# A change to a kernel

A Trainium2 kernel in raw Bass. Each change is traced through the code before it is run; then its result is given, and at the end why.

## The inputs

From the reference program:

~~~python
D_MODEL = 1024
BATCH = 1
SEQ = 1024
DEPTH = 1
MIX_WIDTH = D_MODEL
RWKV_WIDTH = MIX_WIDTH // 2
RWKV_HEAD_DIM = 64
RWKV_HEADS = RWKV_WIDTH // RWKV_HEAD_DIM
RWKV_DECAY_LORA = 64
RWKV_AAA_LORA = 64
RWKV_GATE_LORA = 128
RWKV_GN_EPS = 64e-5
GLA_WIDTH = MIX_WIDTH - RWKV_WIDTH
GLA_HEADS = 4
GLA_DV = GLA_WIDTH // GLA_HEADS
GLA_DK = GLA_DV // 2
GLA_KEY_WIDTH = GLA_HEADS * GLA_DK
GLA_GATE_LORA = 16
GLA_GATE_TEMP = 16.0
GLA_CHUNK = 64
CONV_WIDTH = 3
PLE_DIM = 256
D_FF = -(-8 * D_MODEL // (3 * 256)) * 256
NORM_EPS = 1e-6
RWKV_SPLITS = (RWKV_WIDTH, 2 * RWKV_WIDTH, 3 * RWKV_WIDTH,
               3 * RWKV_WIDTH + 2 * RWKV_DECAY_LORA,
               3 * RWKV_WIDTH + 2 * RWKV_DECAY_LORA + RWKV_AAA_LORA)
RWKV_IN_WIDTH = RWKV_SPLITS[-1] + RWKV_GATE_LORA
GLA_SPLITS = (2 * GLA_KEY_WIDTH + GLA_WIDTH, 2 * GLA_KEY_WIDTH + 2 * GLA_WIDTH)
GLA_IN_WIDTH = GLA_SPLITS[-1] + 2 * GLA_GATE_LORA
IN_WIDTH = RWKV_IN_WIDTH + GLA_IN_WIDTH
CHUNK = 64
def setup_inputs(seed=0):
    out = dict(first_inputs(seed))
    for name, value in second_inputs(seed + 1).items():
        if name != "x":
            out[name + "_2"] = value
    return out
def setup_inputs(seed=0):
    import zlib
    import numpy as np
    out = dict(_drawn_inputs(seed))
    spreads = {}
    factors = {'rwkv_ln_b': 5.726,
     'gla_a_up': 2.943,
     'ple_gate_b': 8.0,
     'ada_b_2': 3.321,
     'norm_gains_2': 7.216}
    for name, (base, spread) in spreads.items():
        noise = np.random.default_rng([zlib.crc32(name.encode()), seed]).standard_normal(out[name].shape)
        drawn = base * np.exp(spread * noise) if base else spread * noise
        out[name] = __import__('jax').numpy.asarray(drawn.astype(out[name].dtype))
    for name, factor in factors.items():
        out[name] = (out[name] * factor).astype(out[name].dtype)
    return out
~~~

## The kernel

This version passes the check below. Parts that the changes do not touch are left out, as marked.

~~~python
from contextlib import ExitStack
import numpy as np
import concourse.bass as bass
from concourse import mybir
P = 128
T = 1024
D = 1024
KD = D // P
HALF = 512
FF = 2816
NF = FF // P
HEAD_PAIRS = 4
BLK = 128
NBLK = T // BLK
CH = 64
# ... lines 16 to 84 left out
    def sem(self, name):
        self.sems.append(self.nc.alloc_semaphore(name=name))
        return self.sems[-1]
# ... lines 88 to 91 left out
def cst(core, name, n=0):
    a = CONST[name] + n
    return core.const[:, a * P:(a + 1) * P] if a < N_STAY else core.rows[:, (a - N_STAY) * P:(a - N_STAY + 1) * P]
# ... lines 95 to 102 left out
class Marks:
    def __init__(self, sem, names):
        self.sem, self.names, self.next = sem, names, 0
    def begin(self, engine):
        engine.sem_inc(self.sem, 1)
    def before(self, turn):
        return self.sem, turn * len(self.names) + 1
# ... lines 110 to 113 left out
    def by(self, name, turn=0):
        return self.sem, turn * len(self.names) + (self.names.index(name) + 2)
# ... lines 116 to 118 left out
def vec(core, name, n=0):
# ... lines 120 to 157 left out
    def __init__(self, core, ctx, name, weights, first=0):
        self.core, self.name, self.weights, self.first, self.kt = core, name, weights, first, weights.shape[2] // P
# ... lines 160 to 173 left out
def dense(core, name, w, act_hi, act_lo, segments, act_epilogue, dve_epilogue=None, pool_epilogue=None,
# ... lines 175 to 179 left out
    with ExitStack() as ctx:
        acc = ctx.enter_context(nc.psum_tensor(f"{name}_acc", [P, 2, T], F32))
        filled, drained, other_loaded = (core.sem(f"{name}_{x}") for x in ("filled", "drained", "other_loaded"))
        block = ctx.enter_context(nc.Block())
# ... lines 184 to 231 left out
        def _(pe):
            def body(m, r, kind):
# ... lines 234 to 237 left out
                for k in range(kt):
                    for part, x in ((w_hi, act_hi), (w_hi, act_lo), (w_lo, act_hi)):
                        for h in range(2):
                            mm = pe.matmul(acc[:, slot, h * HALF:(h + 1) * HALF], part[:, slot, k],
# ... lines 242 to 248 left out
def joint(core, name, y, y_gain, h, gain, shift, hi, lo, store=None, load=None, ahead=None,
# ... lines 250 to 254 left out
    with ExitStack() as ctx:
        sq = ctx.enter_context(nc.sbuf_tensor(f"{name}_sq", [P, slots, HALF], F32))
        tmp = ctx.enter_context(nc.sbuf_tensor(f"{name}_tmp", [P, slots, HALF], F32))
        root = ctx.enter_context(nc.sbuf_tensor(f"{name}_root", [P, len(groups), n_blocks], F32))
        sums = ctx.enter_context(nc.psum_tensor(f"{name}_sums", [P, len(groups), HALF], F32))
        rs = ctx.enter_context(nc.psum_tensor(f"{name}_rs", [P, len(groups), HALF], F32))
# ... lines 261 to 267 left out
        block = ctx.enter_context(nc.Block())
# ... lines 269 to 314 left out
        def _(pe):
            count = 0
            for n in range(len(groups)):
                for m in range(KD):
                    pe.wait_ge(sq_ready, count + 1)
                    for b in range(n_blocks):
                        mm = pe.matmul(sums[:, n, b * P:(b + 1) * P], sq[:, count % slots, b * P:(b + 1) * P],
# ... lines 322 to 326 left out
                for b in range(n_blocks):
                    mm = pe.matmul(rs[:, n, b * P:(b + 1) * P], root[:, n, b:b + 1].to_broadcast([P, P]),
# ... lines 329 to 397 left out
class Modulation:
    def __init__(self, core, ctx, name, dram_ada, c, mod, first, per_step, n_part=6):
        sb = lambda n, shape: ctx.enter_context(core.nc.sbuf_tensor(f"{name}_{n}", shape, F32))
        self.core, self.dram_ada, self.c, self.mod, self.first = core, dram_ada, c, mod, first
        self.ada, self.part = sb("ada", [P, 2, KD, P]), sb("ada_part", [P, n_part, P])
        self.sums = ctx.enter_context(core.nc.psum_tensor(f"{name}_mod", [P, 3 * KD], F32))
        self.loaded = [core.sem(f"{name}_ada_loaded{s}") for s in range(2)]
        self.added, self.used, self.taken, self.scaled = (core.sem(f"{name}_ada_{s}") for s in ("added", "used", "taken", "scaled"))
# ... lines 406 to 437 left out
def gla_project(core, w, xn_hi, xn_lo, z, away, dram_ada, c, mod, dram_const, dram_a_up):
    nc = core.nc
    two = range(2)
    n_tiles = NZG
    with ExitStack() as ctx:
        def sb(name, shape):
            return ctx.enter_context(nc.sbuf_tensor(f"gp_{name}", shape, F32))
# ... lines 445 to 449 left out
        acc = ctx.enter_context(nc.psum_tensor("gp_acc", [P, 2, T], F32))
        side = ctx.enter_context(nc.psum_tensor("gp_side", [P, 3, HALF], F32))
        lora, sums = z[:, 12], z[:, 12:16]
        sem = lambda name: core.sem(f"gp_{name}")
# ... lines 454 to 459 left out
        block = ctx.enter_context(nc.Block())
# ... lines 461 to 619 left out
def gla_mix(core, dram_const, z, y, w):
# ... lines 621 to 624 left out
    two, heads = range(2), range(4)
    with ExitStack() as ctx:
        def sb(name, shape):
            return ctx.enter_context(nc.sbuf_tensor(f"gm_{name}", shape, F32))
# ... lines 629 to 649 left out
        loaded, zeroed, y_taken = core.sem("gm_loaded"), core.sem("gm_zeroed"), core.sem("gm_y_taken")
# ... lines 651 to 664 left out
        block = ctx.enter_context(nc.Block())
        def at(d, j):
            return j if d == 0 else NBLK - 1 - j
        def tokens(d, j):
            return slice(at(d, j) * BLK, at(d, j) * BLK + BLK)
# ... lines 670 to 741 left out
        def _(pe):
            pe_made.begin(pe)
            pe_out.begin(pe)
            def mm(out, lhs, moving, start=True):
                return pe.matmul(out, lhs, moving, start=start, stop=True, skip_group_check=True)
# ... lines 747 to 770 left out
            def scores(j, n):
                pe.wait_ge(*dve_made.by(f"qk{n}", j))
                q, k = (lambda rows, i, own, a=a: ring[rows, slot(j, n), a, i, own] for a in two)
                if n in low_levels:
                    if j:
                        pe.wait_ge(*dve_made.by("masked", j - 1))
                    ins = low_scores(n, q, k)
                else:
                    s = LEVELS[n]
                    if n == 5 and j:
                        pe.wait_ge(*act_high.by("high", j - 1))
                    for i in two:
                        for b in range(BLK // s):
                            keys, queries = (slice(c * s, c * s + s) for c in (b, b ^ 1))
                            for par in two:
                                rows = slice(64 * par, 64 * par + 64)
                                ins = mm(high_of[keys, par, i, queries], k(rows, i, keys), q(rows, i, queries))
                ins.then_inc(*pe_made(f"score{n}"))
# ... lines 789 to 801 left out
            def from_states(j):
                pe.wait_ge(*(dve_made.by("state", j - 1) if j else (zeroed, 1)))
                if j:
                    pe.wait_ge(y_taken, j)
# ... lines 806 to 846 left out
        def _(dve):
# ... lines 848 to 851 left out
            def level_diff(j, n):
# ... lines 853 to 856 left out
                if j * len(LEVELS) + n >= n_ring:
                    before, level = ring_user(j, n)
                    dve.wait_ge(*pe_made.by(f"score{level}", before))
# ... lines 860 to 870 left out
            def state_factors(j, d):
                dve.wait_ge(*act_made.by(f"to_end{d}", j))
                x = qk_s[:, j % 2, d].rearrange("p a i t -> p (a i) t")
                dve.tensor_tensor(x, x, z[:, 0:4, tokens(d, j)], ALU.mult).then_inc(*dve_made(f"qk_s{d}"))
            def level_factors(j, n):
                dve.wait_ge(*act_made.by(f"exp{n}", j))
                x = ring[:, slot(j, n)].rearrange("p a i t -> p (a i) t")
                dve.tensor_tensor(x, x, z[:, 0:4, tokens(0, j)], ALU.mult).then_inc(*dve_made(f"qk{n}"))
# ... lines 879 to 901 left out
            def add_outputs(j):
                dve.wait_ge(*pe_out.by("out", j))
                dve.wait_ge(y_taken, j)
                for d in two:
                    out = y_of[:, :, :, tokens(d, j)]
                    ins = dve.tensor_tensor(out, out, ps_o[:, :, d], ALU.add)
                ins.then_inc(y_taken, 1)
            for j in range(NBLK):
# ... lines 910 to 915 left out
                for n in levels:
# ... lines 917 to 919 left out
                    if n == 3 and j > NBLK // 2:
                        add_outputs(j - 1)
                    if n == 4:
# ... lines 923 to 928 stand in the diff
    with ExitStack() as ctx:
        def sb(name, shape):
            return ctx.enter_context(nc.sbuf_tensor(f"rp_{name}", shape, F32))
        edge = sb("edge", [P, 2, T + 2])
        share = sb("share", [P, 2, NZR])
        ka_rest = sb("ka_rest", [P, HEAD_PAIRS])
# ... lines 935 to 937 left out
        rate = sb("rate", [P, T])
        modulation = Modulation(core, ctx, "rp", dram_ada, c, mod, 3 * KD, (2, 2, 2, 2, 2, 2, 2, 2, 2, 1, 2, 1, 2), 4)
        k_factor = sb("k_factor", [P, T])
        acc = ctx.enter_context(nc.psum_tensor("rp_acc", [P, 2, T], F32))
        side = ctx.enter_context(nc.psum_tensor("rp_side", [P, 3, HALF], F32))
        gla_squares, gla_scale = [z[:, m] for m in range(4)], z[:, 14]
        cum = [[z[:, n + d] for d in two] for n in (0, 2, 8, 10)]
# ... lines 945 to 951 stand in the diff
        tanh_ready, rates_copied, squared, unit_made = (sem(x) for x in ("tanh_ready", "rates_copied", "squared", "unit_made"))
        act_took, dve_took, kk_scaled, kk_rooted = sem("act_took"), sem("dve_took"), sem("kk_scaled"), sem("kk_rooted")
        cum_ready, kk_ready, b_ready, factor_ready, k_ready = (
            sem(f"{x}_ready") for x in ("cum", "kk", "b", "factor", "k"))
        cum_kept, kk_kept, b_kept = ([sem(f"{x}{i}_kept") for i in pairs] for x in ("cum", "kk", "b"))
        block = ctx.enter_context(nc.Block())
# ... lines 958 to 963 left out
        hooks = {(1, 1): both_halves("gla_sum"),
# ... lines 965 to 969 left out
                 (8, 1): both_halves("rate", 0),
                 (9, 0): spread_units("kk_spread", 0, 0), (9, 1): spread_units("kk_spread", 0, 1),
                 (10, 0): both_halves("rate", 1), (10, 1): both_halves("rate", 2),
# ... lines 973 to 978 left out
        def taken(*unit):
            n = units.index(unit) + 1
            own = unit[0] in by_act
            return act_took if own else dve_took, sum((u[0] in by_act) == own for u in units[:n])
        def bank(*unit):
# ... lines 984 to 989 left out
        def _(sp):
# ... lines 991 to 993 left out
            def keep_cum(i):
                for d in two:
                    sp.wait_ge(cum_ready, i * 2 + d + 1)
                    sp.dma_start(row(i, 3 * d), cum[i][d]).then_inc(cum_kept[i], 16)
            def keep_kk(i):
                sp.wait_ge(kk_ready, i + 1)
                sp.dma_start(row(i, 1), kk[i]).then_inc(kk_kept[i], 16)
            def keep_b(i):
                sp.wait_ge(b_ready, i + 1)
                sp.dma_start(row(i, 2), b[i]).then_inc(b_kept[i], 16)
# ... lines 1004 to 1012 left out
            for s in range(NZR):
                if s + 3 < NZR:
                    load_weights(s + 3)
                if s == 3:
                    sp.wait_ge(mixed, 2)
                    sp.dma_start(z[64:128, 13, HALF:T], z[0:64, 13, HALF:T]).then_inc(rates_copied, 16)
                if s in (3, 4, 7, 9):
                    keep_cum((3, 4, 7, 9).index(s))
                if s in (10, 12):
                    keep_kk(s - 10)
                    keep_kk(s - 9)
# ... lines 1024 to 1029 stand in the diff
                sp.wait_ge(b_kept[i], 16)
        @block.scalar
        def _(act):
            def weights_hi(s):
# ... lines 1034 to 1036 left out
                if s == 0:
                    for k in range(0, KD, 2):
                        act.copy(w.w_hi[:, 0, k:k + 2], w.raw[:, 0, k:k + 2]).then_inc(first_hi, 1)
                    act.wait_ge(first_hi, KD // 2)
                    act.sem_inc(w.hi_ready, 1)
                else:
                    act.copy(w.w_hi_of(s), w.raw[:, s % 2]).then_inc(w.hi_ready, 1)
            def drain(s):
# ... lines 1045 to 1047 left out
                act.activation(edge[:, s % 2, 1:T + 1], acc[:, s % 2], ACT.Identity, scale=share[:, 1, ORDER[s]:ORDER[s] + 1]
# ... lines 1049 to 1061 left out
            def removal_rate(i):
# ... lines 1063 to 1065 left out
                for hf in two:
                    act.wait_ge(*made("rate", i, hf))
                    act.activation(half(rate, hf), bank("rate", i, hf), ACT.Sigmoid, bias=vec(core, "a0", i)
                                   ).then_inc(act_took, 1)
                act.wait_ge(*taken("rate", i, 1))
# ... lines 1071 to 1074 left out
            def square(i):
                act.wait_ge(mixed, i + 3)
                if i in (1, 2):
                    act.wait_ge(cum_kept[0], 32)
# ... lines 1079 to 1083 left out
            for s in range(NZR):
# ... lines 1085 to 1115 left out
                if s == 8:
                    decay_rates(3, 1)
                if s == 10:
                    removal_rate(1)
# ... lines 1120 to 1125 stand in the diff
                dve.wait_ge(w.hi_ready, s + 1)
                dve.tensor_tensor(w.lo_of(s), w.raw[:, s % 2], w.w_hi_of(s).bitcast(F32), ALU.subtract).then_inc(w.lo_ready, 1)
            def mix(s):
                out = z[:, PLACE[ORDER[s]]]
# ... lines 1130 to 1132 left out
            def scale_gla(m, hf):
                dve.wait_ge(*made("gla_spread", m, hf))
                y = half(y_gla[:, m], hf)
                dve.scalar_tensor_tensor(y, y, vec(core, "gla_norm"), bank("gla_spread", m, hf), ALU.mult, ALU.mult
                                         ).then_inc(dve_took, 1)
            def gate_gla(m):
                dve.wait_ge(*taken("gla_spread", m, 1))
                dve.tensor_tensor(y_gla[:, m], y_gla[:, m], z[:, 8 + m], ALU.mult).then_inc(gla_gated, 1)
            def accumulate(i):
                for d in two:
                    dve.wait_ge(*taken("decay", i, d, 1))
                    x = cum[i][d] if d == 0 else cum[i][d][:, ::-1]
                    mask = keep[:, 0:T] if d == 0 else keep[:, T:0:-1]
                    dve.tensor_tensor_scan(x, mask, x, 0.0, ALU.mult, ALU.add).then_inc(cum_ready, 1)
            def removal_keys(i, hf):
                dve.wait_ge(*made("kk_spread", i, hf))
                if i == 1:
                    dve.wait_ge(cum_kept[2], 32)
                if i == 2:
                    dve.wait_ge(kk_kept[0], 16)
                    dve.wait_ge(b_ready, 1)
                if i == 3:
                    dve.wait_ge(cum_kept[3], 32)
                dve.scalar_tensor_tensor(half(kk[i], hf), half(z[:, 4 + i], hf), vec(core, "k_k", i), bank("kk_spread", i, hf),
                                         ALU.mult, ALU.mult).then_inc(dve_took, 1)
            def both_removal_keys(i):
                for n in (i, i + 1):
                    dve.wait_ge(*taken("kk_spread", n, 1))
                    dve.sem_inc(kk_ready, 1)
            def removal(i):
                dve.wait_ge(kk_ready, i + 1)
                dve.wait_ge(*taken("rate", i, 1))
                if i:
                    dve.wait_ge(*((cum_kept[3], 32) if i == 1 else (b_kept[i - 1], 16)))
                else:
                    dve.wait_ge(cum_kept[2], 32)
                dve.scalar_tensor_tensor(b[i], kk[i], -1.0, rate[:, :], ALU.mult, ALU.mult).then_inc(b_ready, 1)
# ... lines 1170 to 1178 left out
            for s in range(NZR):
# ... lines 1180 to 1202 left out
                if s == 3:
                    dve.wait_ge(*taken("gla_sum", 1))
# ... lines 1205 to 1210 left out
                if s == 7:
                    for hf in two:
                        dve.wait_ge(*made("norm", hf))
                        dve.tensor_scalar(half(kk_scale, hf), bank("norm", hf), 1e-24, None, ALU.max).then_inc(dve_took, 1)
                        dve.wait_ge(*taken("norm", hf))
                        dve.sem_inc(kk_scaled, 1)
# ... lines 1217 to 1224 left out
        def _(pool):
            def around(s):
# ... lines 1227 to 1230 left out
                if place in (2, 3):
                    pool.wait_ge(cum_kept[1], 32)
                if place == 8:
                    pool.wait_ge(kk_kept[1], 16)
                    pool.wait_ge(b_ready, 2)
                if place == 9:
                    pool.wait_ge(b_kept[0], 16)
                if place == 10:
                    pool.wait_ge(kk_kept[3], 16)
                    pool.wait_ge(b_ready, 4)
                if place == 11:
                    pool.wait_ge(b_kept[3], 16)
                x = edge[:, s % 2]
                pool.tensor_tensor(z[:, place], x[:, 0:T], x[:, 2:T + 2], ALU.add).then_inc(summed, 1)
# ... lines 1245 to 1257 left out
        def _(pe):
# ... lines 1259 to 1313 left out
            def first_tile():
                for k in range(KD):
                    pe.wait_ge(first_hi, k // 2 + 1)
# ... lines 1317 to 1371 left out
def rwkv_mix(core, dram_const, z, mod, gains, prepared):
    nc = core.nc
    levels = range(1, 6)
    n_groups, n_turns = 2, NBLK
    heads = two = range(2)
    chunks = [slice(0, CH), slice(CH, P)]
    with ExitStack() as ctx:
        def sb(name, shape):
            return ctx.enter_context(nc.sbuf_tensor(f"rw_{name}", shape, F32))
        masks = sb("masks", [P, 1 + 2 + 1 + 10, P])
        eye = masks[:, 0, 0:CH]
        both_scores = masks[:, 1:3]
# ... lines 1384 to 1392 stand in the diff
        beta = sb("beta", [P, 2, 2, BLK])
        queried = sb("queried", [P, 2, 2, 2, 2, BLK])
        alpha, rho = queried[:, :, :, :, 0], queried[:, :, :, :, 1]
        beta_end = sb("beta_end", [P, 2, 2, BLK])
        kappa_end = sb("kappa_end", [P, 2, 2, BLK])
        decay = sb("decay", [P, 3, 2, 2, 2])
        beta_tok = sb("beta_tok", [P, 2, 2, 2, BLK])
        kappa_tok = sb("kappa_tok", [P, 2, 2, 2, BLK])
        v_tok = sb("v_tok", [P, 2, 2, 2, BLK])
# ... lines 1402 to 1413 left out
        state_kept = sb("state_kept", [P, 2, 2, CH])
        ps = ctx.enter_context(nc.psum_tensor("rw_ps", [P, 8, 512], F32))
        F0, LX, LT, R0, Y0 = 0, 2, 3, 4, 6
# ... lines 1417 to 1423 stand in the diff
            s = 2 ** n
            first, to_next = (s, 4 * CH - s) if transposed else (0, 4 * CH + s)
            return bass.AP(tensor=a.tensor, offset=a.offset + first,
                           ap=[a.ap[0], [to_next, 2], [2 * s, 4 * CH // (2 * s)], [1, s]])
        def joined_one(a, n, half):
            return a.rearrange("p (b two s) -> p b two s", two=2, s=2 ** n)[:, :, half]
        def compact(bank, first, n):
            return ps[:, bank, first:first + 4 * CH].rearrange("p (d k s) -> p d k s", d=2, s=2 ** n)
# ... lines 1432 to 1441 stand in the diff
            return slice(h * CH, (h + 1) * CH)
        def upto(d):
            return e_rho[:, d, :, :, 1:CH + 1] if d == 0 else e_rho[:, d, :, :, 0:CH]
        def before(d):
            return e_rho[:, d, :, :, 0:CH] if d == 0 else e_rho[:, d, :, :, 1:CH + 1]
# ... lines 1447 to 1454 left out
        def token_banks(n):
            return ps[:, F0:F0 + 2, n * 4 * CH:(n + 1) * 4 * CH].rearrange("p h (a t) -> p h a t", t=CH)
        def by_step(a, m):
            return a[:, ::-1] if m else a[:, :]
        act_exp = Marks(core.sem("rw_act_exp"), ["e_rho", "e_beta", "decay"])
        act_front = Marks(core.sem("rw_act_front"), ["beta_tok", "kappa_tok", "v_tok", "nv"])
        pool_front = Marks(core.sem("rw_pool_front"), ["beta", "kappa", "alpha", "rho", "beta_end", "kappa_end",
                                                       "mp_eye", "xt0"])
        dve_front = Marks(core.sem("rw_dve_front"), ["beta0", "beta1", "kappa0", "kappa1", "x"])
        pe_front = Marks(core.sem("rw_pe_front"), ["beta0", "beta1", "kappa0", "kappa1", "beta_tok", "kappa_tok",
# ... lines 1465 to 1475 left out
        def cum_of(t, d):
            return fed[t // 2 % 2][:, t % 2, d, 4 * d:4 * d + 2]
        def kk_of(t, d):
            return fed[t // 2 % 2][:, t % 2, d, 2 - 2 * d:4 - 2 * d]
        def b_of(t, d):
            return fed[t // 2 % 2][:, t % 2, d, 4 - 2 * d:6 - 2 * d]
# ... lines 1482 to 1485 left out
        def _(sp):
            def feed(t):
                if t >= 4:
                    sp.wait_ge(*pool_front.by("rho", t - 4))
                g, j = divmod(t, n_turns)
                for d in two:
                    sp.dma_start(fed[t // 2 % 2][:, t % 2, d], prepared[:, g, 2 * d:2 * d + 6, tokens(d, j)]
# ... lines 1493 to 1500 stand in the diff
                feed(t)
        @blk.scalar
        def _(act):
# ... lines 1504 to 1510 stand in the diff
                for d in range(2):
                    ins = act.activation(upto(d), by_chunk(cum_of(t, d)), ACT.Exp, scale=-DECAY)
                ins.then_inc(*act_exp("e_rho"))
                if t:
                    act.wait_ge(*pe_front.by("kappa1", t - 1))
                    act.wait_ge(*pool_front.by("kappa_end", t - 1))
                for d in range(2):
                    ins = act.activation(e_beta[:, d], cum_of(t, d), ACT.Exp, scale=DECAY)
                ins.then_inc(*act_exp("e_beta"))
                act.wait_ge(*act_exp.by("e_rho", t))
                if t >= 3:
                    act.wait_ge(*pool_made.by("kept1", t - 3))
                act.copy(decay[:, t % 3, 0], e_rho[:, 0, :, :, CH])
                act.copy(decay[:, t % 3, 1], e_rho[:, 1, :, :, 0]).then_inc(*act_exp("decay"))
            def beta_out(t, par):
                act.wait_ge(*pe_front.by("beta_tok", t))
                act.copy(by_head(beta_tok[:, par]), token_banks(0)).then_inc(*act_front("beta_tok"))
            def kappa_out(t, par):
                act.wait_ge(*pe_front.by("kappa_tok", t))
                act.copy(by_head(kappa_tok[:, par]), token_banks(1)).then_inc(*act_front("kappa_tok"))
            def v_out(t, par):
                act.wait_ge(*pe_front.by("v_tok", t))
                act.copy(by_head(v_tok[:, par]), token_banks(0)).then_inc(*act_front("v_tok"))
            def nv_out(t, last_read):
                act.wait_ge(*pe_front.by("nv", t))
                if last_read is not None:
                    act.wait_ge(*last_read)
                act.copy(flat(nv), ps[:, F0 + 1]).then_inc(*act_front("nv"))
# ... lines 1539 to 1544 left out
            def turn(g, j, t, par, ahead):
# ... lines 1546 to 1562 left out
                if j < n_turns // 2:
                    act.wait_ge(*pe_made.by("y1", t))
                    if g and j == 0:
                        act.wait_ge(y_taken, t)
                    for d in two:
                        ins = act.copy(by_chunk(y[:, :, tokens(d, j)]).rearrange("p q c t -> p c q t"), y_psum(d))
                    ins.then_inc(y_taken, 1)
            turns(turn)
        @blk.gpsimd
        def _(pool):
# ... lines 1573 to 1575 left out
            pool.memset(e_rho[:, 1, :, :, CH:CH + 1], 1.0).then_inc(cleared, 1)
            eyes = eye.rearrange("p (a t) -> p a t", a=1)
            def factors(g, j, t):
                pool.wait_ge(*act_exp.by("e_beta", t))
                if t:
                    pool.wait_ge(*pe_front.by("kappa1", t - 1))
                    pool.wait_ge(*pool_front.by("beta_end", t - 1))
                for d in two:
                    ins = pool.tensor_tensor(beta[:, d], b_of(t, d), e_beta[:, d], ALU.mult)
                ins.then_inc(*pool_front("beta"))
                pool.wait_ge(*pool_front.by("beta", t))
                for d in two:
                    ins = pool.tensor_tensor(kappa[:, d], z[:, 4 + 2 * g:6 + 2 * g, tokens(d, j)], e_beta[:, d], ALU.mult)
                ins.then_inc(*pool_front("kappa"))
            def queries(g, j, t, par):
                pool.wait_ge(*act_exp.by("e_rho", t))
                pool.wait_ge(cleared, 1)
                if t >= 2:
                    pool.wait_ge(*pe_made.by("ya1", t - 2))
                for d in two:
                    ins = pool.tensor_tensor(by_chunk(alpha[:, par, d]), by_chunk(kk_of(t, d)), before(d), ALU.mult)
                ins.then_inc(*pool_front("alpha"))
                for d in two:
                    ins = pool.tensor_tensor(by_chunk(rho[:, par, d]), by_chunk(z[:, 2 * g:2 * g + 2, tokens(d, j)]), upto(d),
                                             ALU.mult)
                ins.then_inc(*pool_front("rho"))
            def ends(t):
                last = decay[:, t % 3].rearrange("p d q (c a) -> p (d q c) a", a=1).to_broadcast([P, 8, CH])
                pool.wait_ge(*act_exp.by("decay", t))
                if t:
                    pool.wait_ge(*pe_front.by("kappa_tok", t - 1))
                pool.wait_ge(*pool_front.by("kappa", t))
                for name, src, dst in (("beta_end", beta, beta_end), ("kappa_end", kappa, kappa_end)):
                    pool.tensor_tensor(dst[:, :].rearrange("p d q (c t) -> p (d q c) t", c=2),
                                       src[:, :].rearrange("p d q (c t) -> p (d q c) t", c=2), last, ALU.mult
                                       ).then_inc(*pool_front(name))
            def kept(t, m, state_made):
                pool.wait_ge(*state_made)
                pool.wait_ge(*act_exp.by("decay", t))
                pool.tensor_tensor(state_kept[:, :], state[:, :], decay_of(t, m), ALU.mult).then_inc(*pool_made(f"kept{m}"))
            def first_inverse(t, par):
                whole_mp = mp[:, par].rearrange("p d h q t -> p (d h q) t")
                pool.wait_ge(*dve_front.by("beta1", t))
                pool.tensor_tensor(whole_mp, whole_mp, eyes.to_broadcast([P, 8, CH]), ALU.add).then_inc(*pool_front("mp_eye"))
                pool.wait_ge(*pool_front.by("mp_eye", t))
                if t:
                    pool.wait_ge(*pe_made.by("xx1", t - 1))
                pool.tensor_tensor(xt0[:, :].rearrange("p d h q t -> p d (h q) t"),
                                   mp[:, par].rearrange("p d h q t -> p d (h q) t"),
# ... lines 1625 to 1631 stand in the diff
            factors(0, 1, 1)
            def turn(g, j, t, par, ahead):
                if ahead:
                    queries(*divmod(t + 1, n_turns), t + 1, 1 - par)
# ... lines 1636 to 1644 left out
        def _(pe):
            for made in (pe_front, pe_made):
                made.begin(pe)
            def mm(out, lhs, moving, start=True):
                return pe.matmul(out, lhs, moving, start=start, stop=True, skip_group_check=True)
            def by_chunks(n, lhs, moving):
                for d in two:
                    for q in two:
                        for h in heads:
                            for c in two:
# ... lines 1655 to 1666 stand in the diff
                return by_chunks(n, lambda h, d, q, c: tile_of_pair(d, q)[rows_of(h), chunks[c]],
                                 lambda h, d, q, c: eye[rows_of(h)])
            def front_beta(t, par, d, banks_free):
                pe.wait_ge(*pool_front.by("rho", t))
                if banks_free is not None:
                    pe.wait_ge(*banks_free)
                if d:
                    pe.wait_ge(*dve_front.by("beta0", t))
                scores(d, beta, par).then_inc(*pe_front(f"beta{d}"))
            def front_kappa(t, par, d):
                pe.wait_ge(*dve_front.by(("beta1", "kappa0")[d], t))
# ... lines 1678 to 1684 stand in the diff
                pe.wait_ge(*act_front.by("beta_tok", t))
                turned(1, lambda d, q: kappa_end[:, d, q]).then_inc(*pe_front("kappa_tok"))
            def front_v(g, j, t):
                pe.wait_ge(*act_front.by("kappa_tok", t))
                turned(0, lambda d, q: z[:, 8 + 2 * g + q, tokens(d, j)]).then_inc(*pe_front("v_tok"))
            def front_nv(t, par):
                pe.wait_ge(*act_front.by("v_tok", t))
                for m in two:
                    for h in heads:
                        for q in two:
                            for c, at in enumerate(chunks):
                                o = (m * 4 + h * 2 + q) * CH
                                ins = mm(ps[at, F0 + 1, o:o + CH], ak[at, par, c ^ m, h, q],
# ... lines 1698 to 1710 stand in the diff
                    for h in heads:
                        for c, at in enumerate(chunks):
                            ins = mm(ps[at, R0 + h, q * CH:(q + 1) * CH], alpha[rows_of(h), par, c ^ m, q, at],
                                     state[rows_of(h), c ^ m, q], start=(q == 0))
                for q in two:
                    for h in heads:
                        for c, at in enumerate(chunks):
                            ins = mm(ps[rows_of(h), R0 + c, 3 * P + q * CH:3 * P + (q + 1) * CH],
                                     kappa_tok[at, par, c ^ m, q, rows_of(h)], v_tok[at, par, c ^ m, q, rows_of(h)],
                                     start=False)
                ins.then_inc(*pe_made(f"rhs{m}"))
            def state_to_output(t, par, m):
                if m:
                    pe.wait_ge(*pe_made.by("y0", t))
                for q in two:
                    for h in heads:
                        for c, at in enumerate(chunks):
                            ins = mm(ps[rows_of(h), Y0 + c, (m * 2 + q) * CH:(m * 2 + q + 1) * CH],
                                     state[rows_of(h), c ^ m, q], rho[rows_of(h), par, c ^ m, q, at],
# ... lines 1730 to 1754 left out
            def turn(g, j, t, par, ahead):
                for n in levels:
                    if n == 1:
                        pe.wait_ge(*dve_front.by("x", t))
# ... lines 1759 to 1792 left out
                    if n == 1:
                        if t:
                            pe.wait_ge(y_taken, t)
# ... lines 1796 to 1825 left out
        def _(dve):
            for made in (dve_front, dve_made, dve_zero, dve_bonus):
# ... lines 1828 to 1830 left out
            dve.wait_ge(mod_ready, 1)
            own = core.vec[:, VEC["gains2"]:VEC["gains2"] + 4 * KD].rearrange("p (a k) -> p a k", k=KD)
            for half in range(2):
                shift, scale, gate = (mod[:, (3 * half + n) * KD:(3 * half + n + 1) * KD] for n in range(3))
# ... lines 1835 to 1840 stand in the diff
                ins = dve.tensor_copy(mx[:, n].rearrange("p d h q t -> p (d h q) t"), eyes.to_broadcast([P, 8, CH]))
            ins.then_inc(eyes_ready, 1)
# ... lines 1843 to 1851 stand in the diff
                dve.wait_ge(*pool_front.by("xt0", t))
                if t:
                    dve.wait_ge(*dve_made.by("xt4", t - 1))
                dve.transpose(flat(x), flat(xt0)).then_inc(*dve_front("x"))
# ... lines 1856 to 1865 left out
            def bonus(g, j, t):
                dve.wait_ge(*pool_front.by("rho", t))
                blocks = slice(NBLK - 1 - j, j + 1, 2 * j + 1 - NBLK)
                for q in two:
                    i = 2 * g + q
                    r, k = (z[:, m].rearrange("p (n t) -> p n t", t=BLK)[:, blocks] for m in (i, 4 + i))
# ... lines 1872 to 1879 left out
            def turn(g, j, t, par, ahead):
# ... lines 1881 to 1912 left out
                if j >= n_turns // 2:
                    dve.wait_ge(*pe_made.by("y1", t))
                    dve.wait_ge(y_taken, t)
# ... lines 1916 to 1920 left out
                    ins.then_inc(y_taken, 1)
# ... lines 1922 to 1924 left out
def rwkv_finish(core, dram_const, dram_lora, z, y_gla, ext, ext_r, ahead):
    nc = core.nc
    with ExitStack() as ctx:
# ... lines 1928 to 1930 left out
        core.rows = ext[:, 39:41].rearrange("p b t -> p (b t)")
        ps = ctx.enter_context(nc.psum_tensor("rf_ps", [P, 8, 512], F32))
# ... lines 1933 to 1939 left out
        block = ctx.enter_context(nc.Block())
# ... lines 1941 to 1961 left out
        def _(pe):
            def product(lhs, rhs, first_bank, **flags):
                for hf in range(2):
                    mm = pe.matmul(ps[0:lhs.shape[-1], first_bank + hf], lhs, rhs[:, hf * HALF:(hf + 1) * HALF], **flags)
# ... lines 1966 to 2045 left out
        self.first, self.made, self.bank, self.by_act, self.by_dve, self.before = {}, [], {}, {}, {}, {}
# ... lines 2047 to 2087 left out
        def sb(name, shape):
            return ctx.enter_context(core.nc.sbuf_tensor(f"be_{name}", shape, F32))
# ... lines 2090 to 2125 left out
class HalfJoint:
    def __init__(self, core, sems, s, ps, plan, before, y, y_ready, y_gain, h, h_loaded=None, norm=False, gain=None,
                 shift=None, x=None, x_free=None):
        self.core, self.sems, self.s, self.ps, self.plan = core, sems, s, ps, plan
# ... lines 2130 to 2190 left out
    def pe(self, pe, at):
        plan, s, sems = self.plan, self.s, self.sems
        for stage, (sum_at, spread_at) in enumerate(((plan.sum_y, plan.spread_y), (plan.sum_h, plan.spread_h))):
            if sum_at == at:
# ... lines 2195 to 2198 left out
                for b in range(HALF // P):
                    mm = pe.matmul(self.ps[:, 4, 4 * stage + b:4 * stage + b + 1], s.total[:, b * P:(b + 1) * P],
                                   cst(self.core, "ones")[:, 0:1], start=True, stop=True)
                mm.then_inc(sems.summed, 1)
            if spread_at == at:
                pe.wait_ge(sems.recip, self.n_sums + stage + 1)
                for b in range(HALF // P):
                    mm = pe.matmul(self.ps[:, 5 + stage, b * P:(b + 1) * P],
# ... lines 2207 to 2280 left out
def back_end(core, a, big, big_r, ext, ext_r, w, gains, out):
# ... lines 2282 to 2284 left out
    with ExitStack() as ctx:
        s = BackScratch(core, ctx)
        ps = ctx.enter_context(nc.psum_tensor("be_ps", [P, 8, HALF], F32))
# ... lines 2288 to 2300 left out
        block = ctx.enter_context(nc.Block())
# ... lines 2302 to 2411 left out
        def _(pe):
# ... lines 2413 to 2418 left out
            def whole(n, x, x_ready=None, joint=None, at=None):
                bank, slot = steps.bank[n, 0], n % 3
# ... lines 2421 to 2423 left out
                for k in range(KD):
# ... lines 2425 to 2428 left out
                    for i, (part, xs) in enumerate(((w.hi[:, slot], x[0]), (w.hi[:, slot], x[1]), (w.lo(slot), x[0]))):
                        mm = pe.matmul(ps[:, bank], part[:, k * P:(k + 1) * P], xs(k), start=(k == 0 and i == 0),
# ... lines 2431 to 2435 left out
            def swiglu(f, half, x_ready):
# ... lines 2437 to 2440 left out
                for j in range(NF):
# ... lines 2442 to 2444 left out
                    for m in range(KD):
                        if j == 0 or m == 0:
                            enter(n, m)
                        for i, (part, x) in enumerate(((w.hi[:, slot], hi), (w.hi[:, slot], lo), (w.lo(slot), hi))):
                            mm = pe.matmul(ps[:, m], part[:, m * P:(m + 1) * P], x, start=(j == 0 and i == 0),
# ... lines 2450 to 2452 left out
            def embedding(n, half):
                slot = n % 3
                pe.wait_ge(p_lo_made, half + 1)
                for g in range(4):
                    enter(n, g)
                    for k in range(2):
                        at = slice((2 * g + k) * P, (2 * g + k + 1) * P)
                        for i, (part, x) in enumerate(((w.hi[:, slot], p_hi), (w.hi[:, slot], p_lo), (w.lo(slot), p_hi))):
                            mm = pe.matmul(ps[:, steps.bank[n, g]], part[:, at], x[:, k, cols(half)],
# ... lines 2462 to 2700 left out
def build(nc, a, out):
    with ExitStack() as ctx:
        core = Core(nc, ctx)
        core.vec = ctx.enter_context(nc.sbuf_tensor("vec", [P, NVEC], F32))
        core.const = ctx.enter_context(nc.sbuf_tensor("const", [P, N_STAY * P], F32))
# ... lines 2706 to 2711 left out
        prepared = nc.dram_tensor("rwkv_prepared", (P, 2, 8, T), F32, kind="Internal").ap()
# ... lines 2713 to 2795 left out
~~~

## The check

Each version is built for the chip and then run in the instruction-level simulator with its race detector on. The run must end, and the outputs must be finite and agree with the reference within bounds. A version can fail by a data race, a semaphore race, a deadlock, NaN or inf, wrong values, a read of memory that it has not written, or a refusal by the build. The simulator fills memory that was never written with NaN and refuses most reads of bytes that still belong to an earlier tile.

## Change 1, to the kernel above

~~~diff
--- before.py
+++ after.py
@@ -923,6 +923,13 @@
                         next_state(j)
                 masked(j)
             add_outputs(NBLK - 1)
+def turn_tokens(d, j):
+    n = j if d == 0 else NBLK - 1 - j
+    return slice(n * BLK, (n + 1) * BLK)
+def fed_pair(pieces):
+    return pieces.rearrange("p (s d k t) -> p s d k t", s=2, d=2, k=6)
+def first_fed(z):
+    return fed_pair(z[:, 12:15].rearrange("p a t -> p (a t)"))
 def rwkv_project(core, w, xn_hi, xn_lo, z, y_gla, dram_ada, c, mod, dram_const, dram_lora, prepared):
     nc = core.nc
     two, pairs = range(2), range(HEAD_PAIRS)
@@ -945,7 +952,7 @@
         squares, kk_scale = [z[:, n] for n in (15, 0, 1, 14)], z[:, 15]
         kk, b = [z[:, n] for n in (14, 8, 14, 10)], [z[:, n] for n in (9, 11, 11, 11)]
         sem = lambda name: core.sem(f"rp_{name}")
-        first_hi = sem("first_hi")
+        first_hi, fed_early, exp_table = sem("first_hi"), sem("fed_early"), sem("exp_table")
         filled, edged, summed, mixed = (sem(x) for x in ("filled", "edged", "summed", "mixed"))
         ready, lora_loaded, keep_loaded, spread_loaded = (sem(x) for x in ("ready", "lora_loaded", "keep_loaded", "spread_loaded"))
         gla_squared, gla_scaled, gla_gated = sem("gla_squared"), sem("gla_scaled"), sem("gla_gated")
@@ -1024,6 +1031,17 @@
                     keep_b(s - 10)
                 if s in (11, 13):
                     keep_b(s - 10)
+            for i in (0, 1):
+                sp.wait_ge(cum_kept[i], 32)
+                sp.wait_ge(kk_kept[i], 16)
+                sp.wait_ge(b_kept[i], 16)
+            sp.wait_ge(kk_kept[2], 16)
+            sp.wait_ge(*taken("rate", 3, 1))
+            fed = first_fed(z)
+            for t in two:
+                for d in two:
+                    sp.dma_start(fed[:, t, d], prepared[:, 0, 2 * d:2 * d + 6, turn_tokens(d, t)]).then_inc(fed_early, 16)
+            sp.wait_ge(fed_early, 64)
             for i in pairs:
                 sp.wait_ge(cum_kept[i], 32)
                 sp.wait_ge(kk_kept[i], 16)
@@ -1120,6 +1138,7 @@
                 if s == 12:
                     removal_rate(3)
             drain(NZR - 1)
+            act.activation(ka_rest[:, 0:1], cst(core, "ones")[:, 0:1], ACT.Exp).then_inc(exp_table, 1)
         @block.vector
         def _(dve):
             def weights_lo(s):
@@ -1384,9 +1403,7 @@
         pairs_t = masks[:, 3].rearrange("p (d t) -> p d t", d=2)
         level_mask = masks[:, 4:14].rearrange("p (n a) t -> p n (a t)", a=2)
         y = sb("y", [P, 2, T])
-        def fed_pair(pieces):
-            return pieces.rearrange("p (s d k t) -> p s d k t", s=2, d=2, k=6)
-        fed = (fed_pair(z[:, 12:15].rearrange("p a t -> p (a t)")), fed_pair(sb("fed", [P, 3 * T])[:, :]))
+        fed = (first_fed(z), fed_pair(sb("fed", [P, 3 * T])[:, :]))
         e_rho = sb("e_rho", [P, 2, 2, 2, CH + 1])
         e_beta = sb("e_beta", [P, 2, 2, BLK])
         kappa = e_beta
@@ -1417,7 +1434,8 @@
         loaded, levels_loaded = core.sem("rw_loaded"), core.sem("rw_levels_loaded")
         fed_loaded = [core.sem(f"rw_fed{s}_loaded") for s in range(4)]
         cleared, mod_ready, eyes_ready = core.sem("rw_cleared"), core.sem("rw_mod_ready"), core.sem("rw_eyes_ready")
-        y_taken = core.sem("rw_y_taken")
+        y_taken, first_queried = core.sem("rw_y_taken"), core.sem("rw_first_queried")
+        first_banks = {"beta0": 0, "beta1": 4, "kappa0": 6, "kappa1": 2}
         def flat(a):
             return a.rearrange("p d h q t -> p (d h q t)")
         def joined(a, n, transposed=False):
@@ -1432,10 +1450,7 @@
         def compact_one(bank, rows, first, n, d, h, q):
             at = first + (d * 4 + h * 2 + q) * (CH // 2)
             return ps[rows, bank, at:at + CH // 2].rearrange("p (b s) -> p b s", s=2 ** n)
-        def block(d, j):
-            return j if d == 0 else NBLK - 1 - j
-        def tokens(d, j):
-            return slice(block(d, j) * BLK, (block(d, j) + 1) * BLK)
+        tokens = turn_tokens
         def by_chunk(a):
             return a.rearrange("p q (c t) -> p q c t", c=2)
         def rows_of(h):
@@ -1493,8 +1508,6 @@
                                  ).then_inc(fed_loaded[t % 4], 16)
             at = CONST["eye64"] * P
             sp.dma_start(masks[:, 0:4].rearrange("p a t -> p (a t)"), dram_const[:, at:at + 4 * P]).then_inc(loaded, 16)
-            feed(0)
-            feed(1)
             sp.dma_start(masks[:, 4:14].rearrange("p a t -> p (a t)"), dram_const[:, at + 4 * P:at + 14 * P]
                          ).then_inc(levels_loaded, 16)
             for t in range(2, n_groups * n_turns):
@@ -1504,7 +1517,8 @@
             for made in (act_exp, act_front, act_made):
                 made.begin(act)
             def exps(t):
-                act.wait_ge(fed_loaded[t % 4], t // 4 * 32 + 32)
+                if t >= 2:
+                    act.wait_ge(fed_loaded[t % 4], (t + 2) // 4 * 32)
                 if t:
                     act.wait_ge(*pool_front.by("rho", t - 1))
                 act.wait_ge(*act_exp.before(t))
@@ -1625,7 +1639,11 @@
                                    pairs_t.rearrange("p d (a t) -> p d a t", a=1).to_broadcast([P, 2, 4, CH]), ALU.mult
                                    ).then_inc(*pool_front("xt0"))
             factors(0, 0, 0)
-            queries(0, 0, 0, 0)
+            pool.wait_ge(cleared, 1)
+            pool.wait_ge(first_queried, 4)
+            pool.wait_ge(*pool_front.by("kappa", 0))
+            pool.sem_inc(*pool_front("alpha"))
+            pool.sem_inc(*pool_front("rho"))
             ends(0)
             pool.wait_ge(loaded, 16)
             first_inverse(0, 0)
@@ -1655,12 +1673,12 @@
                                 o = n * 4 * CH + d * 2 * CH + q * CH
                                 ins = mm(ps[chunks[c], F0 + h, o:o + CH], lhs(h, d, q, c), moving(h, d, q, c))
                 return ins
-            def scores(d, key, par):
+            def scores(d, key, par, bank=F0):
                 for q in two:
                     for h in heads:
                         for c in two:
                             o = d * 4 * CH + q * P
-                            ins = mm(ps[chunks[c], F0 + h, o:o + P], key[rows_of(h), d, q, chunks[c]],
+                            ins = mm(ps[chunks[c], bank + h, o:o + P], key[rows_of(h), d, q, chunks[c]],
                                      queried[rows_of(h), par, d, q, :, chunks[c]])
                 return ins
             def turned(n, tile_of_pair):
@@ -1678,7 +1696,7 @@
                 scores(d, kappa, par).then_inc(*pe_front(f"kappa{d}"))
             def front_beta_tok(t):
                 pe.wait_ge(*pool_front.by("beta_end", t))
-                pe.wait_ge(*dve_front.by("kappa1", t))
+                pe.wait_ge(*dve_front.by("kappa1" if t else "beta0", t))
                 turned(0, lambda d, q: beta_end[:, d, q]).then_inc(*pe_front("beta_tok"))
             def front_kappa_tok(t):
                 pe.wait_ge(*pool_front.by("kappa_end", t))
@@ -1698,13 +1716,17 @@
                                          v_tok[at, par, c ^ m, q, rows_of(h)])
                 ins.then_inc(*pe_front("nv"))
             pe.wait_ge(loaded, 16)
+            pe.wait_ge(*pool_front.by("beta", 0))
+            pe.wait_ge(first_queried, 4)
             for d in two:
-                front_beta(0, 0, d, None)
+                scores(d, beta, 0, first_banks[f"beta{d}"]).then_inc(*pe_front(f"beta{d}"))
+            pe.wait_ge(*pool_front.by("kappa", 0))
             for d in two:
-                front_kappa(0, 0, d)
+                scores(d, kappa, 0, first_banks[f"kappa{d}"]).then_inc(*pe_front(f"kappa{d}"))
             front_beta_tok(0)
             front_kappa_tok(0)
             front_v(0, 0, 0)
+            pe.wait_ge(*dve_front.by("kappa1", 0))
             front_nv(0, 0)
             def from_state(t, par, m):
                 for q in two:
@@ -1835,6 +1857,12 @@
                 dve.scalar_tensor_tensor(gains[:, 3 * half], scale, 1.0, own[:, 2 * half], ALU.add, ALU.mult)
                 dve.tensor_copy(gains[:, 3 * half + 1], shift)
                 dve.tensor_tensor(gains[:, 3 * half + 2], gate, own[:, 2 * half + 1], ALU.mult).then_inc(mod_ready, 1)
+            dve.wait_ge(*act_exp.by("e_rho", 0))
+            dve.wait_ge(cleared, 1)
+            for d in two:
+                dve.tensor_tensor(by_chunk(alpha[:, 0, d]), by_chunk(kk_of(0, d)), before(d), ALU.mult).then_inc(first_queried, 1)
+                dve.tensor_tensor(by_chunk(rho[:, 0, d]), by_chunk(z[:, 0:2, tokens(d, 0)]), upto(d), ALU.mult
+                                  ).then_inc(first_queried, 1)
             dve.wait_ge(loaded, 16)
             eyes = eye.rearrange("p (a t) -> p a t", a=1)
             for n in range(5):
@@ -1843,9 +1871,10 @@
             def front_out(t, par, name):
                 d = int(name[-1])
                 dst = (by_beta if name[:-1] == "beta" else by_kappa)[:, par, d]
+                bank = F0 if t else first_banks[name]
                 dve.wait_ge(*pe_front.by(name, t))
                 dve.tensor_tensor(dst.rearrange("p h q k t -> p h q (k t)"),
-                                  ps[:, F0:F0 + 2, d * 4 * CH:(d + 1) * 4 * CH].rearrange("p h (q t) -> p h q t", q=2),
+                                  ps[:, bank:bank + 2, d * 4 * CH:(d + 1) * 4 * CH].rearrange("p h (q t) -> p h q t", q=2),
                                   both_scores[:, d].rearrange("p (a b t) -> p a b t", a=1, b=1).to_broadcast([P, 2, 2, P]),
                                   ALU.mult).then_inc(*dve_front(name))
             def front_x(t):
~~~

### Trace

1. Hunks in order.
- New module functions `turn_tokens`, `fed_pair`, `first_fed` give a view over `z[:, 12:15]`.
- New semaphores `fed_early` and `exp_table`.
- At the tail of the SP stream in `rwkv_project`: extra waits, then four DMAs from `prepared` into z12..z14, then a wait for 64.
- One ACT Exp writes `ka_rest[:, 0:1]`.
- In `rwkv_mix`: `feed(0)` and `feed(1)` are removed, and the `fed_loaded` thresholds change.
- Pool's `queries(0, …)` is replaced by two `sem_inc`. DVE computes alpha and rho for turn 0 and counts `first_queried`.
- PE's turn-0 scores use banks 0, 4, 6, 2, with new waits, and `front_out` reads the matching banks.

2. View size: z12..z14 hold 3*1024 = 3072 elements per partition, and 2*2*6*128 = 3072. `fed[:, t, d]` is [P, 6, 128]. The source `prepared[:, 0, 2*d:2*d+6, 128 tokens]` has the same shape and the same slice as the old `feed`. Shapes agree.

3. Are the DRAM rows written before the early read? Group 0 needs pairs 0 and 1. The SP waits `cum_kept[i]` 32 (two DMAs), `kk_kept[i]` 16 and `b_kept[i]` 16 for i = 0, 1. The full count of each semaphore means that the data landed. Ordered.

4. Who still uses z12..z14 when the early DMAs write?
- z14 is `kk[0]`, `kk[2]`, `gla_scale` and `squares[3]`. The DMA read of `kk[2]` is closed by `kk_kept[2]` 16.
- DVE also reads `kk[2]` in `removal(2)`. Does anything wait for that? The extra hunk has no `b_ready` wait. However, `keep_b(2)` at s = 12 runs `sp.wait_ge(b_ready, 3)`, and `keep_b(3)` at s = 13 waits for 4, both on the SP before this tail. The third `b_ready` is the completion of `removal(2)`.
- `squares[3]` and `gla_scale` are consumed before `kk[2]` is written there.

5. z13 is the removal-rate LoRA input (the DMA copies its upper half), read by PE for the `rate` units. `taken("rate", 3, 1)` is an ACT count that includes every earlier ACT unit; ACT's read follows `made`, so the PE product was finished. The decay units are drained earlier (`decay_rates(3, 1)` at s == 8). The `rates_copied` DMA precedes the rate products. `PLACE` and `units` are left out. The old `feed(0)` and `feed(1)` already destroyed z12..z14 at the start of the next phase, so nothing there has to survive; only readers inside this phase matter, and those visible are covered.

6. The SP waits stand after its last weight load and its last keep, so no producer they need depends on a later SP instruction. No cycle. `fed_early` gets 4*16 = 64, which is the value waited for, so the data has landed before the SP stream ends.

7. Exp on ACT: input `cst(core, "ones")[:, 0:1]`, output [P, 1] in SBUF, legal. Could it spoil `ka_rest[:, 0]`? Column 0 belongs to pair 0, used around `removal_rate(0)`; the write comes after `drain(NZR - 1)` and after `removal_rate(3)`. The exact reader is left out. By index nothing later wants column 0. `exp_table` has no waiter, which is harmless.

8. Feed counts in `exps`. Each feed adds 32 to `fed_loaded[t % 4]`.
- t = 2: (4)//4*32 = 32, first feed. t = 3: 32.
- t = 4: 6//4*32 = 32, the first feed on semaphore 0, since t = 0 was dropped. t = 5: 32.
- t = 6: 64. t = 8: 64. t = 15: 17//4 = 4, 128; semaphore 3 is fed at 3, 7, 11, 15. Correct.
- t = 0 and 1 need no wait, because the previous phase waited for the data.

9. DVE's turn-0 queries. Inputs: `kk_of(0, d)` is in z; `e_rho` comes after `act_exp.by("e_rho", 0)`; the edge columns come from Pool's memset with `cleared`. The neighbouring edge memset is left out and comes earlier on Pool. Each Q7 core takes its instructions in turn, so completion of the last memset on all eight covers its predecessor. `by_chunk(alpha[:, 0, d])` is [P, 2, 2, 64], as is `before(d)`; both inputs start at partition 0. Four increments, and both waiters ask for 4.

10. Is a consumer of the old Pool events left short? `pool_front` runs: begin 1, beta 2, kappa 3. Pool waits for kappa, cleared and `first_queried` 4, then raises it to 4 and 5. A sequencer increment does not imply completion of engine work, but the kappa wait settles that engine work and `first_queried` settles DVE's. Next come `beta_end` at 6 and so on; the numbering holds.

11. Overwriters. ACT's `exps(1)` rewrites `e_rho` after `rho` of turn 0, hence after DVE's reads. `feed(4)` rewrites z12.. after `rho` 0, which also follows Pool's beta (reads b) and e_beta (reads cum). Both are closed by value 5.

12. Can the start deadlock? ACT `exps(0)` needs only its own begin. DVE needs `mod_ready` (made by itself), e_rho and cleared. Pool issues its memset before `factors(0,…)`, which waits on ACT. PE waits for loaded, beta 2 and `first_queried` 4. Then beta0, beta1, kappa0 and kappa1 scores run without DVE. Pool's `first_inverse` waits for DVE beta1, which PE feeds. The chain runs forward.

13. PSUM banks in turn 0, with o = d*256 + q*128:
- beta0: banks 0,1, cols 0..255.
- beta1: banks 4,5, cols 256..511.
- kappa0: banks 6,7, cols 0..255.
- kappa1: banks 2,3, cols 256..511.
`front_out` reads `bank:bank + 2` at `d*256:(d+1)*256`, the same places. No pair shares a bank, so DVE reading one never meets PE writing another.

14. Return to banks 0,1: `front_beta_tok(0)` waits for DVE beta0, the only DVE reader there. kappa_tok waits for ACT's beta_tok, v for ACT's kappa_tok, and nv for v_tok. The ak operand needs kappa1 masked: `pe.wait_ge(*dve_front.by("kappa1", 0))` stands before `front_nv(0, 0)`. For t ≥ 1 the old wait stays.

15. Banks 2..7 are next used by the turn. PE's turn 0 first waits for `dve_front.by("x", 0)`, numbered after kappa1, so all score reads are over. Do leftover written bits hurt? `from_state` starts each half × bank with `start=(q == 0)`, covering all four combinations, so later `start=False` products meet cleared bits. For Y0 the start flag is left out, but every previous turn also leaves bits there. `dve_zero`'s target is left out, so a conflict with the borrowed banks cannot be shown.

16. PE dropped its `rho` wait; `first_queried` replaces it for queried, and `kappa` has its own wait. Pool's `factors(0, 1, 1)` overwrites beta only after PE's kappa1 of turn 0 and `beta_end`. `e_beta`, which kappa overwrites in place, is rewritten by ACT's `exps(1)` only after PE's kappa1 and Pool's `kappa_end` of turn 0.

17. Three more semaphores and no new SBUF or PSUM tensors. The local `block` function's only visible caller was `tokens`, now replaced.

18. No fault was found. The riskiest access is the early DMA into z14 against DVE's last read of `kk[2]`, closed by `keep_b(2)` with `sp.wait_ge(b_ready, 3)`. Next comes the borrowing of banks 2 to 7, closed by the `x` wait. The forecast is a pass, with some doubt over the left-out `dve_zero` and `units` lines.

Verdict before the run: it passes the check (chance of passing: 83 in 100).

### Result

The version passed the check. It also gave the right result on a Trainium2 chip.

## Why change 1 passed

A near version failed with a data race:

~~~text
RaceCondition: Single-core race (core 0)
READ(rw_e_beta) without proper synchronization with prior op WRITE(rw_e_beta) which is Pool instruction #85, but this READ is only synchronized with Pool instructions through #84.
Prior Instruction I-6577 :  PL TensorTensor wait:S[rw_pool_front]>=2 out=[dt.float32@rw_e_beta_set:[[512, 128], [1, 256]]] in=[dt.float32@big_set+4096:[[20480, 128], [1024, 2], [1, 128]], dt.float32@rw_e_beta_set:[[512, 128], [1, 256]]] op=AluOpType.mult 
[cut]
~~~

From that version to this one:

~~~diff
--- before.py
+++ after.py
@@ -1642,4 +1642,5 @@
             pool.wait_ge(cleared, 1)
             pool.wait_ge(first_queried, 4)
+            pool.wait_ge(*pool_front.by("kappa", 0))
             pool.sem_inc(*pool_front("alpha"))
             pool.sem_inc(*pool_front("rho"))
@@ -1726,4 +1727,5 @@
             front_kappa_tok(0)
             front_v(0, 0, 0)
+            pe.wait_ge(*dve_front.by("kappa1", 0))
             front_nv(0, 0)
             def from_state(t, par, m):
~~~

Pool no longer computes alpha and rho for turn 0. It raises `pool_front` for them with bare `sem_inc` calls. After `begin` (1), beta brings 2 and kappa's completion 3, so `by("kappa", 0)` asks for 3.

Without `pool.wait_ge(*pool_front.by("kappa", 0))`, the sequencer can add 1 and 1 while kappa is still being written, and 3 no longer proves kappa. The near version's message shows this: Pool #85, I-6577, multiplies z by `rw_e_beta` into `rw_e_beta` (kappa is `e_beta`) with only beta's value 2 awaited, and a read is synchronized only through #84. The reader is not named. It is likely PE's turn-0 kappa scores or Pool's `ends(0)`, both of which wait on kappa's value.

With the added wait, kappa has completed and brought the count to 3 before either `sem_inc`, so 3 proves kappa again. The deciding rule is in the code's counts and the PSUM page: a sequencer increment does not signal completion of earlier engine work.

The other differing line, `pe.wait_ge(*dve_front.by("kappa1", 0))`, replaces for `front_nv(0, 0)` the order that `front_beta_tok` gave up by waiting only for `"beta0"` at turn 0. This message does not show its absence failing; that alone is not run.

The trace in hindsight. The forecast was right. Step 10 decided it: it counts beta 2, kappa 3, then 4 and 5, says a sequencer increment does not imply completion, and closes it with the kappa wait, which the near version's race confirms. Step 14 names the second differing line. Step 4's `keep_b(2)` stands in print: line 1024, in the diff, follows the two `keep_kk` lines under `if s in (10, 12):`. The step still rests on the unprinted readers of `squares[3]` and `gla_scale`; step 5 on `units` and `PLACE`; step 7 on the `ka_rest` reader; step 15 on `dve_zero` and the Y0 start flag. The pass, in the simulator and on a chip, leaves no visible failure from these doubts. Step 18 ranked the z14 load as riskiest, while the near version broke at step 10's place.

To carry over. When engine work that counted on a shared ordered semaphore moves to another engine and is replaced by bare `sem_inc` calls, check that the sequencer first waits for the completion of every earlier engine event on that semaphore. When a turn's waits are loosened, check which later reads relied on the old one.
